# A change to a kernel

A Trainium2 kernel in Tile. Each change is traced through the code before it is run; then its result is given, and at the end why.

## The inputs

From the reference program:

~~~python
D_MODEL = 1024
BATCH = 1
SEQ = 512
DEPTH = 2
SSM_HEAD_DIM = 64
SSM_HEADS = D_MODEL // SSM_HEAD_DIM
SSM_WIDTH = SSM_HEADS * SSM_HEAD_DIM
SSM_GROUPS = 2
SSM_STATE = 128
SSM_CONV = 7
SSM_CHUNK = 128
ATTN_HEAD_DIM = 64
ATTN_HEADS = D_MODEL // ATTN_HEAD_DIM
ATTN_KV_HEADS = ATTN_HEADS // 4
ATTN_WIDTH = ATTN_HEADS * ATTN_HEAD_DIM
KV_WIDTH = ATTN_KV_HEADS * ATTN_HEAD_DIM
WINDOW = 128
ATTN_BLOCK = 128
KEY_SPAN = ATTN_BLOCK + 2 * WINDOW
REL_BUCKETS = 32
REL_MAX_DIST = 128
MIX_WIDTH = SSM_WIDTH + ATTN_WIDTH
D_FF = 256 * ((8 * D_MODEL // 3 + 255) // 256)
FFN_CONV = 3
NORM_EPS = 1e-6
BC_WIDTH = SSM_GROUPS * SSM_STATE
CONV_CH = SSM_WIDTH + 2 * BC_WIDTH
Z_END = SSM_WIDTH
XBC_END = Z_END + CONV_CH
DT_END = XBC_END + 2 * SSM_HEADS
Q_END = DT_END + ATTN_WIDTH
K_END = Q_END + KV_WIDTH
IN_COLS = K_END + KV_WIDTH
kernel_name = "hymba_ssd_swa_convffn_encoder"
_drawn_inputs = setup_inputs
def setup_inputs(seed: int = 0) -> dict:
    key = jax.random.key(seed)
    ks = jax.random.split(key, 20)
    f32 = jnp.float32
    def nrm(k, shape, scale):
        return jax.random.normal(k, shape, f32) * scale
    dt0 = jnp.exp(jax.random.uniform(ks[6], (DEPTH, 2, SSM_HEADS), f32,
                                     math.log(1e-3), math.log(1e-1)))
    return {
        "x": nrm(ks[0], (BATCH, SEQ, D_MODEL), 1.0),
        "rel_bias": nrm(ks[1], (REL_BUCKETS, ATTN_HEADS), 0.5),
        "norm1_w": 1.0 + nrm(ks[2], (DEPTH, D_MODEL), 0.05),
        "w_in": nrm(ks[3], (DEPTH, D_MODEL, IN_COLS), D_MODEL ** -0.5),
        "conv_w": nrm(ks[4], (DEPTH, SSM_CONV, CONV_CH), SSM_CONV ** -0.5),
        "conv_b": nrm(ks[5], (DEPTH, CONV_CH), 0.01),
        "dt_bias": dt0 + jnp.log(-jnp.expm1(-dt0)),
        "a_log": jnp.log(jax.random.uniform(ks[7], (DEPTH, 2, SSM_HEADS), f32, 1.0, 16.0)),
        "d_skip": 1.0 + nrm(ks[8], (DEPTH, SSM_HEADS), 0.1),
        "ssm_norm_w": 1.0 + nrm(ks[9], (DEPTH, SSM_WIDTH), 0.05),
        "attn_sink": nrm(ks[10], (DEPTH, ATTN_HEADS), 0.5),
        "w_out": nrm(ks[11], (DEPTH, MIX_WIDTH, D_MODEL), MIX_WIDTH ** -0.5),
        "norm2_w": 1.0 + nrm(ks[12], (DEPTH, D_MODEL), 0.05),
        "w_up": nrm(ks[13], (DEPTH, D_MODEL, 2 * D_FF), D_MODEL ** -0.5),
        "ffn_conv_w": nrm(ks[14], (DEPTH, FFN_CONV, D_FF), FFN_CONV ** -0.5),
        "ffn_conv_b": nrm(ks[15], (DEPTH, D_FF), 0.01),
        "w_down": nrm(ks[16], (DEPTH, D_FF, D_MODEL), D_FF ** -0.5),
        "final_norm_w": 1.0 + nrm(ks[17], (D_MODEL,), 0.05),
    }
def setup_inputs(seed=0):
    import zlib
    import numpy as np
    out = dict(_drawn_inputs(seed))
    spreads = {}
    factors = {'conv_b': 3.829, 'attn_sink': 8.0, 'ffn_conv_b': 8.0}
    for name, (base, spread) in spreads.items():
        noise = np.random.default_rng([zlib.crc32(name.encode()), seed]).standard_normal(out[name].shape)
        drawn = base * np.exp(spread * noise) if base else spread * noise
        out[name] = __import__('jax').numpy.asarray(drawn.astype(out[name].dtype))
    for name, factor in factors.items():
        out[name] = (out[name] * factor).astype(out[name].dtype)
    return out
~~~

## The kernel

This version passes the check below. Parts that the changes do not touch are left out, as marked.

~~~python
from contextlib import ExitStack
import concourse.bass as bass
import concourse.tile as tile
from concourse import mybir
from concourse._compat import with_exitstack
F32 = mybir.dt.float32
F32R = mybir.dt.float32r
AF = mybir.ActivationFunctionType
ALU = mybir.AluOpType
PSUM = bass.MemoryType.PSUM
DRAM = bass.MemoryType.DRAM
P = 128
L = 512
NT = L // P
D = 1024
KT = D // P
DEPTH = 2
GROUPS = 2
GH = 8
HD = 64
SSM_W = 1024
X0 = 1024
# ... lines 23 to 28 left out
NKV = 4
FF = 2816
FT = FF // P
SPAN = 384
NEG = -1.0e30
EPS = 1e-6
LAG = 2
TAIL = 3
WBUF = 3
RBUF = 3
RATE_A = 1.2
RATE_S = 1.4
# ... lines 41 to 64 left out
):
    nc = tc.nc
    mm, turn128 = nc.tensor.matmul, nc.tensor.transpose
    V, S, G = nc.vector, nc.scalar, nc.gpsimd
    def f(ap):
        return ap.bitcast(F32)
    def pool(name, **kw):
        return tc.tile_pool(name=name, **kw)
# ... lines 73 to 77 left out
    smp = ctx.enter_context(pool("small", bufs=4))
# ... lines 79 to 82 left out
    def nm(s):
        uid[0] += 1
        return f"{s}_{uid[0]}"
    def dense_bank():
        return psd.tile([P, 512], F32, tag="d", name=nm("pd"))
    def small_bank():
        return pss.tile([P, 512], F32, tag="s", name=nm("psm"))
# ... lines 90 to 94 left out
    def take(key):
        idx = order[key]
        with tc.high_priority():
            prep_split(idx + WBUF)
            prep_raw(idx + WBUF + RBUF - 1)
        return splits.pop(key)
    def kcols(w, kt0, nkt, c0, ncol):
        return w[kt0 * P : (kt0 + nkt) * P, c0 : c0 + ncol].rearrange("(k p) c -> p k c", p=P)
    def multi_unit(w, kt0, nkt, cols):
        tot = sum(c[1] for c in cols)
        pieces = []
        off = 0
        for c0, ncol in cols:
            pieces.append((kt0, nkt, c0, ncol, off, tot))
            off += ncol
        return pieces
    def prep_raw(n):
        while pos["raw"] < min(n, len(units)):
            key, (w, pieces) = units[pos["raw"]]
            raw = rawp.tile([P, 1024], F32, tag="raw", name=nm("raw"))
            for kt0, nkt, c0, ncol, off, pitch in pieces:
                dst = raw[:, : nkt * pitch].rearrange("p (k c) -> p k c", k=nkt)
                nc.sync.dma_start(dst[:, :, off : off + ncol], kcols(w, kt0, nkt, c0, ncol))
            raws[key] = raw
            pos["raw"] += 1
    def prep_split(n):
        while pos["split"] < min(n, len(units)):
            prep_raw(pos["split"] + 1)
            key, (w, pieces) = units[pos["split"]]
            used = pieces[0][1] * pieces[0][5]
            raw = raws.pop(key)
            hi = wp.tile([P, 1024], F32R, tag="whi", name=nm("whi"))
            lo = wp.tile([P, 1024], F32R, tag="wlo", name=nm("wlo"))
            S.copy(hi[:, :used], raw[:, :used])
            V.tensor_tensor(lo[:, :used], raw[:, :used], f(hi[:, :used]), ALU.subtract)
            splits[key] = (hi, lo)
            pos["split"] += 1
    def add_unit(key, w, kt0, nkt, cols):
        order[key] = len(units)
        units.append((key, (w, multi_unit(w, kt0, nkt, cols))))
# ... lines 135 to 138 left out
        def pair(name, cols):
            for j in range(2):
                add_unit((i, name, j), wi, 4 * j, 4, cols)
# ... lines 142 to 165 left out
    def tri(name, op, base, cm, step, src):
        t = cp.tile([P, P], F32R, name=name)
        G.affine_select(out=t, in_=src, pattern=[[step, P]], compare_op=op, fill=0.0, base=base, channel_multiplier=cm)
        return t
    x_dram = dp.tile([L, D], F32, name="x_dram")
    def stream_tile():
        return xp.tile([P, D], F32, tag="x4", name=nm("x4"))
    def load_x(src):
        tiles = [stream_tile() for _ in range(NT)]
        for t in range(NT):
            nc.sync.dma_start(tiles[t], src[t * P : (t + 1) * P, :])
        return tiles
    def norm_weight(npool, src):
        wb = npool.tile([P, D], F32, tag="wb", name=nm("wb"), bufs=1 if npool is npool0 else 2)
        nc.sync.dma_start(wb, src.unsqueeze(0).broadcast_to([P, D]))
        return wb
# ... lines 182 to 184 left out
    def load_x0(t):
        for h in range(2):
            hs = slice(512 * h, 512 * h + 512)
            nc.sync.dma_start(x_sb[t][:, hs], x_in[t * P : (t + 1) * P, hs])
# ... lines 189 to 196 left out
    ones = cp.tile([P, P], F32, name="ones")
    G.memset(ones, 1.0)
    warm = cp.tile([P, 1], F32, name="warm")
    S.activation(warm, ones[:, 0:1], AF.Exp)
    ident = cp.tile([P, P], F32, name="ident")
    G.affine_select(out=ident, in_=ones, pattern=[[-1, P]], compare_op=ALU.is_equal, fill=0.0, base=0, channel_multiplier=1)
    mhalf = cp.tile([P, 1], F32, name="mhalf")
    G.memset(mhalf, -0.5)
    def load_toep(g):
        src = table[4 * g : 4 * g + 4].unsqueeze(0).broadcast_to([P, 4, 512])
        nc.gpsimd.dma_start(toep[g].rearrange("h p c -> p h c"), src)
    def setup():
        for dst, row, n, r in ((cprm, crow, 12, DEPTH * 8), (fprm, frow, FT, DEPTH * 4), (nprm, nrow, KT, DEPTH)):
            ps = small_bank()
            pv = ps[:, : n * r].rearrange("p (a b) -> p a b", a=n)
            for j in range(n):
                turn128(pv[:, j, :], row[:, j * P : (j + 1) * P], ident[:r, :r])
            V.tensor_copy(dst, pv)
    def mm3(o, lh, ll, rh, rl, start, stop):
        mm(o, lh, rh, start=start, stop=False)
        mm(o, lh, rl, start=False, stop=False)
        mm(o, ll, rh, start=False, stop=stop)
    def act_tile(dt=F32R):
        return tp.tile([P, 4, L], dt, tag="t8", name=nm("t8"))
    def rstd_of(ss, n, width=1):
        ms = smp.tile([P, width], F32, tag=f"ms{width}", name=nm("ms"))
        G.tensor_scalar(ms, ss, 1.0 / n, EPS, ALU.mult, ALU.add)
        rs = smp.tile([P, width], F32, tag=f"rs{width}", name=nm("rs"))
        G.tensor_tensor(rs, ms, mhalf.broadcast_to([P, width]), ALU.pow)
        return rs
    def norm_token(npool, t, wb, dst):
        xn = npool.tile([P, D], F32, tag="xn", name=nm("xn"), bufs=4)
        ss = smp.tile([P, 2], F32, tag="ss", name=nm("ss"))
        halves = [slice(512 * b, 512 * b + 512) for b in range(2)]
        for b, cs in enumerate(halves):
            sq = xn[:, cs]
            if dst is None and b == 0:
                G.tensor_tensor(sq, x_sb[t][:, cs], wb[:, cs], ALU.mult)
                sq = npool.tile([P, 512], F32, tag="sq", name=nm("sq"), bufs=2)
            S.activation(sq, x_sb[t][:, cs], AF.Square, scale=1.0 / 32.0, accum_out=ss[:, b : b + 1])
        rs = smp.tile([P, 1], F32, tag="rs1", name=nm("rs"))
        G.tensor_scalar(rs, ss[:, 0:1], ss[:, 1:2], EPS, ALU.add, ALU.add)
        G.tensor_tensor(rs, rs, mhalf, ALU.pow)
        for b, cs in enumerate(halves):
            if dst is None:
                if b == 0:
                    S.mul(xn[:, cs], xn[:, cs], rs)
                else:
                    V.scalar_tensor_tensor(xn[:, cs], x_sb[t][:, cs], rs, wb[:, cs], ALU.mult, ALU.mult)
                nc.sync.dma_start(out[t * P : (t + 1) * P, cs], xn[:, cs])
            elif b == 0:
                V.scalar_tensor_tensor(xn[:, cs], x_sb[t][:, cs], rs, wb[:, cs], ALU.mult, ALU.mult)
            else:
                S.mul(xn[:, cs], x_sb[t][:, cs], rs)
                G.tensor_tensor(xn[:, cs], xn[:, cs], wb[:, cs], ALU.mult)
        if dst is None:
            return
        for b in range(2):
            ps = small_bank()
            pv = ps.rearrange("p (k c) -> p k c", k=4)
            for j in range(4):
                kt = 4 * b + j
                turn128(pv[:, j, :], xn[:, kt * P : (kt + 1) * P], ident)
            h, l = dst[b]
            hs, ls = h[:, :, t * P : (t + 1) * P], l[:, :, t * P : (t + 1) * P]
            S.copy(hs, pv)
            V.tensor_tensor(ls, pv, f(hs), ALU.subtract)
    def ws_part(key, j, acts, banks, w=None, sl=slice(0, L)):
        hi, lo = w or take(key + (j,))
        hv = hi.rearrange("p (k c) -> p k c", k=4)
        lv = lo.rearrange("p (k c) -> p k c", k=4)
        ah, al = acts[j]
        for c in range(2):
            cs = slice(c * P, (c + 1) * P)
            for k in range(4):
                mm3(
                    banks[c][:, sl],
                    hv[:, k, cs],
                    lv[:, k, cs],
                    ah[:, k, sl],
                    al[:, k, sl],
                    start=(j == 0 and k == 0),
                    stop=(j == 1 and k == 3),
                )
    def ws_pair(key, acts, parts=1):
        banks = [dense_bank() for _ in range(2)]
        if parts == 1:
            for j in range(2):
                ws_part(key, j, acts, banks)
        else:
            ws = [take(key + (j,)) for j in range(2)]
            n = L // parts
            for p in range(parts):
                for j in range(2):
                    ws_part(key, j, acts, banks, ws[j], slice(p * n, (p + 1) * n))
        return banks
    def bc_last(ap, n):
        return ap.unsqueeze(2).broadcast_to([P, ap.shape[1], n])
    def conv(dst, src, taps, bias, nt):
        half = nt // 2
        S.activation(dst, src, AF.Identity, bias=bias, scale=taps[half])
        for k in range(nt):
            d = k - half
            if d == 0:
                continue
            lo, hi = max(0, -d), min(L, L - d)
            V.scalar_tensor_tensor(dst[:, lo:hi], src[:, lo + d : hi + d], taps[k], dst[:, lo:hi], ALU.mult, ALU.add)
    class Side:
        def __init__(self):
            self.steps = []
            self.credit = 0.0
        def run(self, gen, rate):
            for _ in gen:
                self.credit = min(self.credit + rate, 2.0)
                while self.credit >= 1.0 and self.steps:
                    self.credit -= 1.0
                    self.steps.pop(0)()
        def finish(self):
            while self.steps:
                self.steps.pop(0)()
    hT = [(act_tile(), act_tile()) for _ in range(2)]
    t_le = tri("t_le", ALU.is_ge, 0, -1, 1, ones)
    t_ge = tri("t_ge", ALU.is_ge, 0, 1, -1, ones)
    t_gt = tri("t_gt", ALU.is_gt, 0, 1, -1, ones)
    t_lt = tri("t_lt", ALU.is_gt, 0, -1, 1, ones)
    def bcast(name, src, width):
        t = cp.tile([P, width], F32, name=name)
        nc.scalar.dma_start(t, src.unsqueeze(0).broadcast_to([P, width]))
        return t
    dtb_all = bcast("dtb_all", dt_bias.rearrange("a b c -> (a b c)"), DEPTH * 32)
    alog_all = bcast("alog_all", a_log.rearrange("a b c -> (a b c)"), DEPTH * 32)
    skip_all = bcast("skip_all", d_skip.rearrange("a b -> (a b)"), DEPTH * 16)
    sink_all = bcast("sink_all", attn_sink.rearrange("a b -> (a b)"), DEPTH * 16)
    expa_all = cp.tile([P, DEPTH * 32], F32, name="expa_all")
    S.activation(expa_all, alog_all, AF.Exp)
    cprm = cp.tile([P, 12, DEPTH * 8], F32, name="cprm")
    fprm = cp.tile([P, FT, DEPTH * 4], F32, name="fprm")
    nprm = cp.tile([P, KT, DEPTH], F32, name="nprm")
    table = dp.tile([16, 512], F32, name="table")
    sums = [dp.tile([NT, 32, P], F32, name=f"sums{i}") for i in range(DEPTH)]
    toep = [dp.tile([4, P, 512], F32, name=f"toep{g}") for g in range(NKV)]
    setupx = ctx.enter_context(ExitStack())
    fp0 = setupx.enter_context(pool("setup", bufs=1, reuse_waits="tile", side="right"))
    rb = fp0.tile([32, 32], F32, name="rb")
    oh = fp0.tile([32, 512], F32, name="oh")
    tb = fp0.tile([32, 512], F32, name="tb")
# ... lines 343 to 350 left out
    crow = fp0.tile([DEPTH * 8, 1536], F32, name="crow")
    frow = fp0.tile([DEPTH * 4, FF], F32, name="frow")
    nrow = fp0.tile([DEPTH, SSM_W], F32, name="nrow")
# ... lines 354 to 363 left out
    for i in range(DEPTH):
        side = Side()
        with ExitStack() as mix:
            ep = mix.enter_context(pool(f"mixer_{i}", bufs=1, reuse_waits="tile"))
            def g_ws(key, acts, done):
                banks = [dense_bank() for _ in range(2)]
                for j in range(2):
                    ws_part(key, j, acts, banks)
                    if j == 1:
                        done(banks)
                    yield
            v_sb = ep.tile([P, NT, 256], F32, name=nm("v"))
            run = ep.tile([P, NT, 2, 16], F32, name=nm("run"))
            dts = ep.tile([P, NT, 32], F32, name=nm("dts"))
            ex = ep.tile([P, 6, NT, 16], F32, name=nm("ex"))
            sd = ep.tile([P, 2, NT, 16], F32, name=nm("sd"))
            dtx = ExitStack()
            dtp = dtx.enter_context(pool(f"dt_{i}", bufs=1, reuse_waits="tile"))
            xdt = dtp.tile([P, NT, 32], F32, name=nm("xdt"))
            vw = [take((i, "vdt", j)) for j in range(3)]
            vb = [dense_bank() for _ in range(NT)]
            for t, j in ((t, j) for t in range(NT) for j in range(3)):
                k0, n = ((0, 3), (3, 3), (6, 2))[j]
                hv, lv = (w[:, : n * 288].rearrange("p (k c) -> p k c", k=n) for w in vw[j])
                sl = slice(t * P, (t + 1) * P)
                for k in range(n):
                    kt = k0 + k
                    ah, al = hT[kt // 4]
                    mm3(vb[t][:, :288], ah[:, kt % 4, sl], al[:, kt % 4, sl], hv[:, k], lv[:, k], kt == 0, kt == KT - 1)
                if j == 2:
                    S.copy(v_sb[:, t, :], vb[t][:, :256])
                    V.tensor_tensor(xdt[:, t, :], vb[t][:, 256:288], dtb_all[:, 32 * i : 32 * i + 32], ALU.add)
            def dt_step():
                def et(name, shape, dt=F32):
                    return dtp.tile([P] + shape, dt, name=nm(name))
                sp_e = et("sp_e", [NT, 32])
                sp_w = et("sp_w", [NT, 32])
                sp_w2 = et("sp_w2", [NT, 32])
                sp_a = et("sp_a", [NT, 32])
                V.scalar_tensor_tensor(sp_e, xdt, -1.0, xdt, ALU.mult, ALU.min)
                S.activation(sp_e, sp_e, AF.Exp)
                V.tensor_scalar(sp_w, sp_e, 2.0, None, ALU.add)
                V.reciprocal(sp_w, sp_w)
                V.tensor_tensor(sp_w, sp_w, sp_e, ALU.mult)
                V.tensor_tensor(sp_w2, sp_w, sp_w, ALU.mult)
                V.tensor_scalar(sp_a, sp_w2, 1.0 / 17.0, None, ALU.mult)
                for n in (15, 13, 11, 9, 7, 5, 3):
                    V.scalar_tensor_tensor(sp_a, sp_a, 1.0 / n, sp_w2, ALU.add, ALU.mult)
                V.scalar_tensor_tensor(sp_a, sp_a, 1.0, sp_w, ALU.add, ALU.mult)
                V.tensor_scalar(dts, xdt, 0.0, None, ALU.max)
                V.scalar_tensor_tensor(dts, sp_a, 2.0, dts, ALU.mult, ALU.add)
                adt = sp_e
                V.scalar_tensor_tensor(
                    adt,
                    dts,
                    -1.0,
                    expa_all[:, 32 * i : 32 * i + 32].unsqueeze(1).broadcast_to([P, NT, 32]),
                    ALU.mult,
                    ALU.mult,
                )
                ps = small_bank()
                cum = ps[:, : 6 * 64].rearrange("p (n c h) -> p n c h", n=6, c=NT)
                for n, (m, o) in enumerate(
                    ((f(t_le), 0), (f(t_gt), 0), (f(t_ge), 16), (f(t_lt), 16), (ones, 0), (ones, 16))
                ):
                    mm(cum[:, n], m, adt[:, :, o : o + 16], start=True, stop=True)
                S.activation(ex, cum, AF.Exp)
                for d in range(2):
                    S.copy(run[:, :, d], cum[:, 2 * d])
                psr = small_bank()
                for c in range(NT):
                    turn128(psr[:32, c * P : (c + 1) * P], run[:, c].rearrange("p d h -> p (d h)"), ident)
                runT = dtp.tile([32, NT, P], F32, name=nm("runT"))
                V.tensor_copy(runT, psr[:32].rearrange("p (c l) -> p c l", c=NT))
                nc.gpsimd.dma_start(sums[i].rearrange("c r l -> r c l"), runT)
                V.tensor_tensor(sd[:, 0], ex[:, 1], dts[:, :, 0:16], ALU.mult)
                V.tensor_tensor(sd[:, 1], ex[:, 3], dts[:, :, 16:32], ALU.mult)
            if i == 0:
                setup()
# ... lines 443 to 449 left out
            def k_done(kb):
                for h in range(NKV):
                    r = (h % 2) * HD
                    src = kb[h // 2][r : r + HD, :]
                    for o in (0, HD):
                        S.copy(kst_h[o : o + HD, h], src)
                    for o in (0, HD):
                        V.tensor_tensor(kst_l[o : o + HD, h], src, f(kst_h[r : r + HD, h]), ALU.subtract)
            side.run(g_ws((i, "k"), hT, k_done), 0)
            class Item:
                pass
            def attn_scores(it):
# ... lines 462 to 467 left out
                m4 = smp.tile([P, 4], F32, tag="m4", name=nm("m4"))
                s4 = ap.tile([P, 4, SPAN + 2], F32, tag="s4", name=nm("s4"), bufs=3)
                G.tensor_copy(s4[:, :, w], sink4)
                for h in range(4):
                    ps = small_bank()
                    q = it.qst[h][:, n * P : (n + 1) * P]
                    mm(ps[:, :w], q, kst_h[:, g, it.k0 : it.k0 + w], start=True, stop=False)
                    mm(ps[:, :w], q, kst_l[:, g, it.k0 : it.k0 + w], start=False, stop=True)
                    V.tensor_tensor_reduce(
                        out=s4[:, h, :w],
                        in0=ps[:, :w],
                        in1=it.bias[h // 2][:, h % 2, it.j0 : it.j1],
                        scale=1.0,
                        scalar=sink4[:, h : h + 1],
                        op0=ALU.add,
                        op1=ALU.max,
                        accum_out=m4[:, h : h + 1],
                    )
                nm4 = smp.tile([P, 4], F32, tag="nm4", name=nm("nm4"))
                V.tensor_scalar(nm4, m4, -1.0, None, ALU.mult)
                den = smp.tile([P, 4], F32, tag="den", name=nm("den"))
                for h in range(4):
                    S.activation(
                        s4[:, h, : w + 1], s4[:, h, : w + 1], AF.Exp, bias=nm4[:, h : h + 1], accum_out=den[:, h : h + 1]
                    )
                rd = smp.tile([P, 4], F32, tag="rd", name=nm("rd"))
                V.reciprocal(rd, den)
                for h in range(4):
                    if h % 2:
                        S.mul(s4[:, h, :w], s4[:, h, :w], rd[:, h : h + 1])
                    else:
                        V.tensor_scalar(s4[:, h, :w], s4[:, h, :w], rd[:, h : h + 1], None, ALU.mult)
                it.s4 = s4
            def attn_turn(it):
                it.pts = []
                for b in range(it.w // P):
                    ps = small_bank()
                    for h in range(4):
                        c = ((h % 2) * 2 + h // 2) * P
                        turn128(ps[:, c : c + P], it.s4[:, h, b * P : (b + 1) * P], ident)
                    pt = ap.tile([P, 512], F32, tag="pt", name=nm("pt"), bufs=4)
                    S.copy(pt, ps)
                    it.pts.append(pt)
            def attn_values(it):
                po = small_bank()
                nb = it.w // P
                for b in range(nb):
                    for c in range(2):
                        mm(
                            po[c * HD : (c + 1) * HD, :256],
                            v_sb[:, it.k0 // P + b, it.g * HD : (it.g + 1) * HD],
                            it.pts[b][:, c * 256 : (c + 1) * 256],
                            start=(b == 0),
                            stop=(b == nb - 1),
                        )
                S.copy(it.mix[:, :, it.n * P : (it.n + 1) * P], po[:, :256].rearrange("p (k c) -> p k c", k=2))
            line = []
            def attn_push(it):
                line.append(it)
                k = len(line)
                if k >= LAG + 2 and line[k - LAG - 2]:
                    attn_values(line[k - LAG - 2])
                if k >= LAG + 1 and line[k - LAG - 1]:
                    attn_turn(line[k - LAG - 1])
                if it:
                    attn_scores(it)
            def g_q(g):
                def done(qb):
                    qst = []
                    for h in range(4):
                        q = ap.tile([P, L], F32R, tag="qst", name=nm("q"), bufs=8)
                        r = (h % 2) * HD
                        src = qb[h // 2][r : r + HD, :]
                        S.mul(q[r : r + HD], src, HD ** -0.5)
                        V.scalar_tensor_tensor(
                            q[HD - r : 2 * HD - r], src, HD ** -0.5, f(q[r : r + HD]), ALU.mult, ALU.subtract
                        )
                        qst.append(q)
                    mixA.append(stream_tile().rearrange("p (k c) -> p k c", k=2))
                    items = []
                    for n in range(NT):
                        it = Item()
                        it.g, it.n, it.qst, it.mix = g, n, qst, mixA[g]
                        items.append(it)
                    def first(items=items):
                        bias = []
                        for b in range(2):
                            bt = ap.tile([P, 2, SPAN], F32, tag="bias", name=nm("bias"), bufs=2)
                            src = bass.AP(
                                tensor=toep[g].tensor,
                                offset=toep[g].offset + 2 * b * P * 512 + 127,
                                ap=[[511, P], [P * 512, 2], [1, SPAN]],
                            )
                            nc.gpsimd.dma_start(bt, src)
                            bias.append(bt)
                        if i == 0 and g < NKV - 1:
                            load_toep(g + 1)
                        for it in items:
                            it.bias = bias
                    first()
                    for it in items:
                        side.steps.append(lambda it=it: attn_push(it))
                yield from g_ws((i, f"q{g}"), hT, done)
            turns = []
            def flush():
                while turns:
                    turns.pop(0)()
            def xbc(g, r):
                def stage(banks, cts, dsts):
                    for bank, ct, dst in zip(banks, cts, dsts):
                        prm = cprm[:, ct, 8 * i : 8 * i + 8]
                        conv(dst, bank, [prm[:, k : k + 1] for k in range(7)], prm[:, 7:8], 7)
                    for dst in dsts:
                        S.activation(dst, dst, AF.Silu)
                def bc_done(banks):
                    bT = ep.tile([P, L], F32, tag="xT", name=nm("bT"), bufs=2)
                    cT = ep.tile([P, L], F32, tag="cT", name=nm("cT"), bufs=2)
                    stage(banks, (8 + g, 10 + g), (bT, cT))
                    r.update(bT=bT, cT=cT)
                    turns.append(bc_turn)
                def bc_turn():
                    bT, cT = r["bT"], r["cT"]
                    ps = small_bank()
                    for c in range(NT):
                        turn128(ps[:, c * P : (c + 1) * P], bT[:, c * P : (c + 1) * P], ident)
                    bk = ep.tile([P, L], F32, tag="bk", name=nm("bk"), bufs=2)
                    S.copy(bk, ps)
                    cbf = ep.tile([P, L], F32, tag="cbf", name=nm("cbf"), bufs=2)
                    cbb = ep.tile([P, L], F32, tag="cbb", name=nm("cbb"), bufs=2)
                    ps = small_bank()
                    for c in range(NT):
                        sl = slice(c * P, (c + 1) * P)
                        mm(ps[:, sl], bT[:, sl], cT[:, sl], start=True, stop=True)
                    pv = ps.rearrange("p (c l) -> p c l", c=NT)
                    for dst, m in ((cbf, t_le), (cbb, t_ge)):
                        V.tensor_tensor(
                            dst.rearrange("p (c l) -> p c l", c=NT),
                            pv,
                            f(m).unsqueeze(1).broadcast_to([P, NT, P]),
                            ALU.mult,
                        )
                    r.update(bk=bk, cbf=cbf, cbb=cbb)
                def x_done(b, banks):
                    flush()
                    if b == 0:
                        r["xk"] = act_tile(F32)
                    xk = r["xk"]
                    xTs = [ep.tile([P, L], F32, tag="xT", name=nm("xT"), bufs=2) for _ in range(2)]
                    stage(banks, (4 * g + 2 * b, 4 * g + 2 * b + 1), xTs)
                    for c2, xT in enumerate(xTs):
                        def turn(xT=xT, col=(2 * b + c2) * P):
                            ps = small_bank()
                            for c in range(NT):
                                turn128(ps[:, c * P : (c + 1) * P], xT[:, c * P : (c + 1) * P], ident)
                            S.copy(xk[:, :, col : col + P], ps.rearrange("p (c k) -> p c k", c=NT))
                        turns.append(turn)
                def bc_first(banks):
                    flush()
                    bc_done(banks)
# ... lines 627 to 629 left out
            def g_z(g, r):
                sz = act_tile(F32)
                r["sz"] = sz
                for half in range(2):
                    ws = [take((i, f"z{g}{half}", j)) for j in range(2)]
                    cs = slice(256 * half, 256 * half + 256)
                    for tp in range(2):
                        bank = dense_bank()
                        for t in (2 * tp, 2 * tp + 1):
                            o = bank[:, (t % 2) * 256 : (t % 2) * 256 + 256]
                            sl = slice(t * P, (t + 1) * P)
                            for kt in range(KT):
                                hv, lv = (w.rearrange("p (k c) -> p k c", k=4)[:, kt % 4] for w in ws[kt // 4])
                                ah, al = hT[kt // 4]
                                mm3(o, ah[:, kt % 4, sl], al[:, kt % 4, sl], hv, lv, kt == 0, kt == KT - 1)
                        flush()
                        S.activation(sz[:, 2 * tp : 2 * tp + 2, cs], bank.rearrange("p (t c) -> p t c", t=2), AF.Silu)
                        yield
            mixS = [None, None]
            def ssd_steps(sp, g, r):
                h0 = GH * g
                xk, bk, cT, cbf, cbb = (r[k] for k in ("xk", "bk", "cT", "cbf", "cbb"))
                def s2(tag, bufs):
                    return sp.tile([P, 512], F32, tag=tag, name=nm(tag), bufs=bufs)
                def v3(t):
                    return t.rearrange("p (h c) -> p h c", h=GH)
                def v4(t):
                    return t.rearrange("p (h c) -> p h c", h=4)
                prev = [{}, {}]
                def states(step):
                    for d in range(2):
                        c = step if d == 0 else NT - 1 - step
                        nxt = c + 1 if d == 0 else c - 1
                        xf = s2("xf", 2)
                        V.tensor_tensor(v3(xf), v3(xk[:, c]), bc_last(sd[:, d, c, h0 : h0 + GH], HD), ALU.mult)
                        st = s2("st", 6)
                        if step:
                            G.tensor_tensor(v3(st), v3(prev[d][c]), bc_last(ex[:, 4 + d, c, h0 : h0 + GH], HD), ALU.mult)
                        ps = small_bank()
                        mm(ps, bk[:, c * P : (c + 1) * P], xf, start=True, stop=True)
                        if step:
                            V.tensor_tensor(st, st, ps, ALU.add)
                        else:
                            S.copy(st, ps)
                        prev[d][nxt] = st
                rows, dcb, ems, pys = {}, {}, {}, {}
                def fetch(u):
                    c, hq = u // 2, 2 * g + u % 2
                    rw = sp.tile([P, 2, 4, P], F32, tag="rows", name=nm("rows"), bufs=3)
                    src = bass.AP(
                        tensor=sums[i].tensor,
                        offset=sums[i].offset + (c * 32 + 4 * hq) * P,
                        ap=[[0, P], [16 * P, 2], [1, 4 * P]],
                    )
                    nc.gpsimd.dma_start(rw.rearrange("p d h l -> p d (h l)"), src)
                    rows[u] = rw
                def build(u):
                    c, hh = u // 2, h0 + 4 * (u % 2)
                    dd = s2("dd", 3)
                    cs = slice(c * P, (c + 1) * P)
                    for h in range(4):
                        hs = slice(h * P, (h + 1) * P)
                        S.mul(dd[:, hs], cbf[:, cs], dts[:, c, hh + h : hh + h + 1])
                        V.scalar_tensor_tensor(
                            dd[:, hs], cbb[:, cs], dts[:, c, 16 + hh + h : 17 + hh + h], dd[:, hs], ALU.mult, ALU.add
                        )
                    dcb[u] = dd
                def decay(u):
                    c, hh = u // 2, h0 + 4 * (u % 2)
                    rw = rows.pop(u)
                    V.tensor_tensor(
                        rw, rw, run[:, c, :, hh : hh + 4].unsqueeze(3).broadcast_to([P, 2, 4, P]), ALU.subtract
                    )
                    em = s2("em", 3)
                    V.tensor_tensor(v4(em), rw[:, 0], rw[:, 1], ALU.min)
                    S.activation(em, em, AF.Exp)
                    V.tensor_tensor(em, em, dcb[u], ALU.mult)
                    ems[u] = em
                def inner(u):
                    c, half = u // 2, u % 2
                    if half == 0:
                        pys[c] = small_bank()
                    for h in range(4):
                        hc = (4 * half + h) * HD
                        mm(
                            pys[c][:, hc : hc + HD],
                            ems[u][:, h * P : (h + 1) * P],
                            xk[:, c, hc : hc + HD],
                            start=True,
                            stop=True,
                        )
                ss = smp.tile([P, NT], F32, tag="gss", name=nm("gss"))
                def outer(c):
                    y = s2("y", 2)
                    G.tensor_tensor(v3(y), v3(xk[:, c]), bc_last(skip_all[:, 16 * i + h0 : 16 * i + h0 + GH], HD), ALU.mult)
                    for d in range(2):
                        if c not in prev[d]:
                            continue
                        po = small_bank()
                        mm(po, cT[:, c * P : (c + 1) * P], prev[d][c], start=True, stop=True)
                        yo = s2("yo", 2)
                        V.tensor_tensor(v3(yo), v3(po), bc_last(ex[:, 2 * d, c, h0 : h0 + GH], HD), ALU.mult)
                        G.tensor_tensor(y, y, yo, ALU.add)
                    V.tensor_tensor(y, y, pys[c], ALU.add)
                    sz = r["sz"]
                    V.tensor_tensor(sz[:, c], sz[:, c], y, ALU.mult)
                    S.activation(y, sz[:, c], AF.Square, accum_out=ss[:, c : c + 1])
                def scale():
                    rs = rstd_of(ss, 512, NT)
                    sz = r["sz"]
                    for c in range(NT):
                        S.mul(sz[:, c], sz[:, c], rs[:, c : c + 1])
                    mixS[g] = (act_tile(), act_tile())
                def turn(js):
                    oh_, ol_ = mixS[g]
                    sz = r["sz"]
                    for j in js:
                        wcol = nprm[:, 4 * g + j, i : i + 1]
                        ps = small_bank()
                        for c in range(NT):
                            turn128(ps[:, c * P : (c + 1) * P], sz[:, c, j * P : (j + 1) * P], ident)
                        S.activation(oh_[:, j], ps, AF.Copy, scale=wcol)
                        V.scalar_tensor_tensor(ol_[:, j], ps, wcol, f(oh_[:, j]), ALU.mult, ALU.subtract)
                def step(k):
                    if k + 1 in range(8):
                        fetch(k + 1)
                    if k - 1 in range(NT - 1):
                        states(k - 1)
                    if k - 2 in range(8):
                        inner(k - 2)
                    if k - 1 in range(8):
                        decay(k - 1)
                    c, odd = divmod(k - 2, 2)
                    if odd and c in range(NT):
                        outer(c)
                    if k in range(8):
                        build(k)
                steps = [lambda k=k: step(k) for k in range(-1, 10)]
                steps.append(scale)
                steps += [lambda: turn((0, 1)), lambda: turn((2, 3))]
                return steps
            r0, r1 = {}, {}
            xs0, xs1 = xbc(0, r0), xbc(1, r1)
            dense = [xs0[0], g_q(0), xs0[1], g_q(1), xs0[2], g_q(2), xs1[0], g_q(3), xs1[1], xs1[2]]
            for n, gen in enumerate(dense):
                side.run(gen, RATE_A if n > 1 else 0)
                if n == 7:
                    side.steps += [lambda: attn_push(None)] * (LAG + 1)
            flush()
            side.finish()
# ... lines 780 to 782 left out
            side.steps += ssd_steps(sp, 0, r0)
            side.run(g_z(0, r0), RATE_S)
            side.run(g_z(1, r1), RATE_S)
            mixT = []
            for b in range(2):
                h, l = act_tile(), act_tile()
                for k in range(4):
                    a = mixA[2 * b + k // 2][:, k % 2]
                    S.copy(h[:, k], a)
                    V.tensor_tensor(l[:, k], a, f(h[:, k]), ALU.subtract)
                mixT.append((h, l))
            side.steps += ssd_steps(sp, 1, r1)
            x_sb = load_x(x_in if i == 0 else x_dram)
            def g_out(half):
                banks = [dense_bank() for _ in range(NT)]
                for j in range(6):
# ... lines 799 to 801 left out
                    for t in range(NT):
                        for k in range(2):
                            kt = 2 * j + k
                            ah, al = mixT[kt // 4] if kt < 8 else mixS[0]
                            sl = slice(t * P, (t + 1) * P)
                            mm3(banks[t], ah[:, kt % 4, sl], al[:, kt % 4, sl], hv[:, k], lv[:, k], kt == 0, kt == 11)
                    if j == 5:
                        for t in range(NT):
                            xs = x_sb[t][:, half * 512 : half * 512 + 512]
                            V.tensor_tensor(xs, xs, banks[t], ALU.add)
                    yield
            for half in range(2):
                side.run(g_out(half), RATE_S)
            side.finish()
            spx.close()
        def token_outer(key, nkt, acts, after):
            banks = [(dense_bank(), small_bank()) for _ in range(NT)]
            def part(t, kts, ws):
                sl = slice(t * P, (t + 1) * P)
                for half in range(2):
                    for kt, (hi, lo) in zip(kts, ws):
                        ah, al = acts(kt)
                        cs = slice(512 * half, 512 * half + 512)
                        mm3(banks[t][half], ah[:, sl], al[:, sl], hi[:, cs], lo[:, cs], kt == 0, kt == nkt - 1)
            for kt in range(nkt - TAIL):
                w = take(key + (kt,))
# ... lines 828 to 831 left out
            for t in range(NT):
                part(t, kts, last)
                for half in range(2):
                    xs = x_sb[t][:, half * 512 : half * 512 + 512]
                    V.tensor_tensor(xs, xs, banks[t][half], ALU.add)
                if t:
                    after(t - 1)
            after(NT - 1)
        with ExitStack() as ffn:
# ... lines 841 to 850 left out
            for ft in range(0, FT, 4):
# ... lines 852 to 854 left out
                else:
                    p_sb += [fp.tile([P, L], F32, name=nm("p")) for _ in range(FT - ft)]
            for p in range(FT // 2):
                gb = ws_pair((i, f"g{p}"), h2, 2 if p == 0 else 1)
                sg = []
                for c in range(2):
                    ft = 2 * p + c
                    prm = fprm[:, ft, 4 * i : 4 * i + 4]
                    s = fp.tile([P, L], F32, tag="sg", name=nm("sg"), bufs=4)
# ... lines 864 to 867 left out
                for c in range(2):
                    V.tensor_tensor(p_sb[2 * p + c], sg[c], ub[c], ALU.mult)
            cache = {}
            def p_split(kt):
                if kt not in cache:
                    h = fp.tile([P, L], F32R, tag="ph", name=nm("ph"), bufs=3)
                    l = fp.tile([P, L], F32R, tag="pl", name=nm("pl"), bufs=3)
                    S.copy(h, p_sb[kt])
                    V.tensor_tensor(l, p_sb[kt], f(h), ALU.subtract)
                    cache[kt] = (h, l)
                return cache[kt]
# ... lines 879 to 881 left out
            def after(t):
                norm_token(fp, t, wb, hT)
                if not lastw:
                    nc.sync.dma_start(x_dram[t * P : (t + 1) * P, :], x_sb[t])
            token_outer((i, "dn"), FT, p_split, after)
_INS = [
# ... lines 888 to 890 left out
def _onehot():
    import numpy as np
    starts = (12, 16, 23, 32, 46, 64, 91)
    oh = np.zeros((32, 512), np.float32)
    for m in range(127, 384):
        rel = m - 255
        n = abs(rel)
        b = n if n < 8 else 8 + sum(n >= s for s in starts)
        oh[b + (16 if rel > 0 else 0), m] = 1.0
    return oh
def kernel(**inputs):
# ... lines 902 to 911 left out
    for name, a in given.items():
        arrays[f"in_{name}_dram"] = a
        args.append(nc.dram_tensor(f"in_{name}_dram", a.shape, _mybir.dt.from_np(a.dtype), kind="ExternalInput").ap())
    args.append(nc.dram_tensor("out_0_dram", (L, D), F32, kind="ExternalOutput").ap())
# ... lines 916 to 920 left out
~~~

## The check

Each version is built for the chip and then run in the instruction-level simulator with its race detector on. The run must end, and the outputs must be finite and agree with the reference within bounds. A version can fail by a data race, a semaphore race, a deadlock, NaN or inf, wrong values, a read of memory that it has not written, or a refusal by the build. The simulator fills memory that was never written with NaN and refuses most reads of bytes that still belong to an earlier tile. Tile gives a tile its slot at its first write; tiles of one tag take their slots in the order in which the code first writes them, while other ready work may be reordered; a deadlock over slots is found when the kernel is built. The race detector takes semaphore waits and drains, with what follows from them, as order. Queue order serves between TensorE's matmuls and transposes, except in the row-tile case below; on another engine it does not order a compute instruction's write after an earlier compute instruction's read, whatever the distance. It also counts as data races, when nothing orders them, two engines on one PSUM bank and 32-partition quadrant, reads included; two matmuls from different row tiles of one tiling mode into one bank and quadrant; and two Pool instructions in which different Q7 cores both read or both write the same 16 partitions, the cores being counted from each operand's start partition. A wait on an engine's compute instruction covers its earlier compute instructions. Most reads of SBUF or PSUM bytes last written under another tensor's name are refused, padding included.

## Change 1, to the kernel above

~~~diff
--- before.py
+++ after.py
@@ -319,6 +319,7 @@
     t_ge = tri("t_ge", ALU.is_ge, 0, 1, -1, ones)
     t_gt = tri("t_gt", ALU.is_gt, 0, 1, -1, ones)
     t_lt = tri("t_lt", ALU.is_gt, 0, -1, 1, ones)
+    behind = t_gt.bitcast(mybir.dt.int32)
     def bcast(name, src, width):
         t = cp.tile([P, width], F32, name=name)
         nc.scalar.dma_start(t, src.unsqueeze(0).broadcast_to([P, width]))
@@ -373,12 +374,13 @@
                         done(banks)
                     yield
             v_sb = ep.tile([P, NT, 256], F32, name=nm("v"))
-            run = ep.tile([P, NT, 2, 16], F32, name=nm("run"))
+            own = ep.tile([P, NT, 2, 16], F32, name=nm("own"))
             dts = ep.tile([P, NT, 32], F32, name=nm("dts"))
             ex = ep.tile([P, 6, NT, 16], F32, name=nm("ex"))
             sd = ep.tile([P, 2, NT, 16], F32, name=nm("sd"))
             dtx = ExitStack()
             dtp = dtx.enter_context(pool(f"dt_{i}", bufs=1, reuse_waits="tile"))
+            run = dtp.tile([P, NT, 2, 16], F32, name=nm("run"))
             xdt = dtp.tile([P, NT, 32], F32, name=nm("xdt"))
             vw = [take((i, "vdt", j)) for j in range(3)]
             vb = [dense_bank() for _ in range(NT)]
@@ -428,8 +430,16 @@
                 ):
                     mm(cum[:, n], m, adt[:, :, o : o + 16], start=True, stop=True)
                 S.activation(ex, cum, AF.Exp)
+                V.tensor_scalar(sp_w, dts, 1e-37, None, ALU.max)
+                S.activation(sp_a, sp_w, AF.Ln)
+                S.activation(sp_w2, sp_a, AF.Exp, scale=-1.0)
+                V.tensor_tensor(sp_w, sp_w, sp_w2, ALU.mult)
+                V.scalar_tensor_tensor(sp_a, sp_w, -1.0, sp_a, ALU.add, ALU.add)
                 for d in range(2):
                     S.copy(run[:, :, d], cum[:, 2 * d])
+                V.tensor_tensor(
+                    own.rearrange("p c d h -> p c (d h)"), sp_a, run.rearrange("p c d h -> p c (d h)"), ALU.subtract
+                )
                 psr = small_bank()
                 for c in range(NT):
                     turn128(psr[:32, c * P : (c + 1) * P], run[:, c].rearrange("p d h -> p (d h)"), ident)
@@ -592,21 +602,28 @@
                         turn128(ps[:, c * P : (c + 1) * P], bT[:, c * P : (c + 1) * P], ident)
                     bk = ep.tile([P, L], F32, tag="bk", name=nm("bk"), bufs=2)
                     S.copy(bk, ps)
-                    cbf = ep.tile([P, L], F32, tag="cbf", name=nm("cbf"), bufs=2)
-                    cbb = ep.tile([P, L], F32, tag="cbb", name=nm("cbb"), bufs=2)
+                    cb = ep.tile([P, L], F32, tag="cb", name=nm("cb"), bufs=2)
                     ps = small_bank()
                     for c in range(NT):
                         sl = slice(c * P, (c + 1) * P)
                         mm(ps[:, sl], bT[:, sl], cT[:, sl], start=True, stop=True)
-                    pv = ps.rearrange("p (c l) -> p c l", c=NT)
-                    for dst, m in ((cbf, t_le), (cbb, t_ge)):
-                        V.tensor_tensor(
-                            dst.rearrange("p (c l) -> p c l", c=NT),
-                            pv,
-                            f(m).unsqueeze(1).broadcast_to([P, NT, P]),
-                            ALU.mult,
+                    S.copy(cb, ps)
+                    own_cb = smp.tile([P, NT], F32, tag="own_cb", name=nm("own_cb"))
+                    for c in range(NT):
+                        sl = slice(c * P, (c + 1) * P)
+                        junk = ep.tile([P, P], F32, tag="junk", name=nm("junk"), bufs=2)
+                        V.scalar_tensor_tensor(
+                            junk, ps[:, sl], 1.0, ident, ALU.mult, ALU.mult, accum_out=own_cb[:, c : c + 1]
                         )
-                    r.update(bk=bk, cbf=cbf, cbb=cbb)
+                    skf = ep.tile([P, NT, GH], F32, tag="skf", name=nm("skf"), bufs=2)
+                    V.tensor_tensor(skf, dts[:, :, 16 + GH * g : 16 + GH * g + GH], bc_last(own_cb, GH), ALU.mult)
+                    V.tensor_tensor(
+                        skf,
+                        skf,
+                        skip_all[:, 16 * i + GH * g : 16 * i + GH * g + GH].unsqueeze(1).broadcast_to([P, NT, GH]),
+                        ALU.add,
+                    )
+                    r.update(bk=bk, cb=cb, skf=skf)
                 def x_done(b, banks):
                     flush()
                     if b == 0:
@@ -648,7 +665,7 @@
             mixS = [None, None]
             def ssd_steps(sp, g, r):
                 h0 = GH * g
-                xk, bk, cT, cbf, cbb = (r[k] for k in ("xk", "bk", "cT", "cbf", "cbb"))
+                xk, bk, cT, cb, skf = (r[k] for k in ("xk", "bk", "cT", "cb", "skf"))
                 def s2(tag, bufs):
                     return sp.tile([P, 512], F32, tag=tag, name=nm(tag), bufs=bufs)
                 def v3(t):
@@ -672,7 +689,7 @@
                         else:
                             S.copy(st, ps)
                         prev[d][nxt] = st
-                rows, dcb, ems, pys = {}, {}, {}, {}
+                rows, ems, pys = {}, {}, {}
                 def fetch(u):
                     c, hq = u // 2, 2 * g + u % 2
                     rw = sp.tile([P, 2, 4, P], F32, tag="rows", name=nm("rows"), bufs=3)
@@ -683,27 +700,19 @@
                     )
                     nc.gpsimd.dma_start(rw.rearrange("p d h l -> p d (h l)"), src)
                     rows[u] = rw
-                def build(u):
-                    c, hh = u // 2, h0 + 4 * (u % 2)
-                    dd = s2("dd", 3)
-                    cs = slice(c * P, (c + 1) * P)
-                    for h in range(4):
-                        hs = slice(h * P, (h + 1) * P)
-                        S.mul(dd[:, hs], cbf[:, cs], dts[:, c, hh + h : hh + h + 1])
-                        V.scalar_tensor_tensor(
-                            dd[:, hs], cbb[:, cs], dts[:, c, 16 + hh + h : 17 + hh + h], dd[:, hs], ALU.mult, ALU.add
-                        )
-                    dcb[u] = dd
                 def decay(u):
                     c, hh = u // 2, h0 + 4 * (u % 2)
                     rw = rows.pop(u)
-                    V.tensor_tensor(
-                        rw, rw, run[:, c, :, hh : hh + 4].unsqueeze(3).broadcast_to([P, 2, 4, P]), ALU.subtract
+                    for h in range(4):
+                        for d in range(2):
+                            S.activation(rw[:, d, h], rw[:, d, h], AF.Exp, bias=own[:, c, d, hh + h : hh + h + 1])
+                    V.copy_predicated(
+                        rw[:, 0], behind.unsqueeze(1).broadcast_to([P, 4, P]), rw[:, 1]
                     )
                     em = s2("em", 3)
-                    V.tensor_tensor(v4(em), rw[:, 0], rw[:, 1], ALU.min)
-                    S.activation(em, em, AF.Exp)
-                    V.tensor_tensor(em, em, dcb[u], ALU.mult)
+                    V.tensor_tensor(
+                        v4(em), rw[:, 0], cb[:, c * P : (c + 1) * P].unsqueeze(1).broadcast_to([P, 4, P]), ALU.mult
+                    )
                     ems[u] = em
                 def inner(u):
                     c, half = u // 2, u % 2
@@ -721,7 +730,7 @@
                 ss = smp.tile([P, NT], F32, tag="gss", name=nm("gss"))
                 def outer(c):
                     y = s2("y", 2)
-                    G.tensor_tensor(v3(y), v3(xk[:, c]), bc_last(skip_all[:, 16 * i + h0 : 16 * i + h0 + GH], HD), ALU.mult)
+                    G.tensor_tensor(v3(y), v3(xk[:, c]), bc_last(skf[:, c], HD), ALU.mult)
                     for d in range(2):
                         if c not in prev[d]:
                             continue
@@ -762,8 +771,6 @@
                     c, odd = divmod(k - 2, 2)
                     if odd and c in range(NT):
                         outer(c)
-                    if k in range(8):
-                        build(k)
                 steps = [lambda k=k: step(k) for k in range(-1, 10)]
                 steps.append(scale)
                 steps += [lambda: turn((0, 1)), lambda: turn((2, 3))]
~~~

### Trace

1. Hunks in order.
- H1: `behind`, an int32 view of `t_gt`.
- H2: `own` [P,4,2,16] enters `ep`; `run` moves to `dtp`.
- H3: ln(dt) is formed in `sp_w`, `sp_a`, `sp_w2`; `own = ln dt - run`.
- H4: `cbf`/`cbb` give way to an unmasked `cb`. New are `own_cb` (smp), `junk` and `skf` (ep, bufs=2); the bank `ps` is now read by ScalarE and VectorE.
- H5: `ssd_steps` unpacks `cb`, `skf`.
- H6: `dcb` is dropped.
- H7: `build` goes; `decay` does eight biased Exps in place on `rw`, then `copy_predicated`, then a multiply by `cb`.
- H8: `outer` uses `skf[:, c]`.
- H9: the `build(k)` call goes.

2. H1, the orientation of the masks. With `tri("t_le", is_ge, 0, -1, 1)` the affine value is -p + j, so `t_le[p,j] = 1` for j >= p. `t_ge` has p - j >= 0 and `t_gt` has p - j > 0. This agrees with the passing use: `mm(cum[:, 0], t_le, adt)` gives out[m] = sum over k <= m, an inclusive prefix. `behind[p,j]` is therefore nonzero for p > j. `G.affine_select` writes these bytes under the name `t_gt` before any layer starts. Whether the builder takes an int32 view of a float32r tile as a predicate, the Trainium skill does not say; all three operands start at partition 0, which meets the rule behind NCC_IBIR297.

3. H2, does anything read `run` after `dtp` closes? The printed readers are the new `tensor_tensor` into `own` and `turn128(psr..., run[:, c]...)`, both inside `dt_step`. The old reader in `decay` is removed by H7. `own` lives in `ep` and outlasts the SSD steps. The call of `dt_step` and the closing of `dtx` are not among the printed lines.

4. H3, reuse of the scratch tiles. `sp_w`, `sp_w2` and `sp_a` are last read by the lines that form `dts`; `adt` is `sp_e`, which the new lines leave alone. Tile tracks the write-after-read edges. With a = Ln(w), the result is (w·exp(-a) - 1) + a, one Newton step on the logarithm. For dt near 0.01, a is about -4.6 and exp(-a) about 100, all finite. Even at the clamp, exp(85.2) is 1e37, below the fp32 limit. `own` as [P,4,32] has column d·16+h, which matches `dts[:, :, 0:16]` forward and `16:32` backward. `run` is written by `S.copy` on the lines just above its read.

5. H4, the bank. `S.copy(cb, ps)` and four `V.scalar_tensor_tensor(junk, ps[:, sl], ...)` read the same bank in one tile; Tile serialises same-bank pairs of two engines within a tensor, so the pair is ordered. Each Vector instruction has one PSUM input. `own_cb[p,c]` is the diagonal B_p·C_p of chunk c, if the accumulator sums. Tag `junk` has 2 slots and four write-only tiles per group, each released after its write. `cb` and `skf` are allocated once per group, two groups into 2 slots, held until `ssd_steps`, so no third tile waits. `dts` is written in `dt_step`, whose call is left out. Space falls: two 2 KiB tags ×2 become one, plus 1 KiB of `junk` and 256 B of `skf`, and `dd` (6 KiB) goes.

6. H7 and H8, the arithmetic of the kept entries. `fetch` gives `rw[p,d,h,l] = run[l,c,d,hh+h]`: offset (c·32 + 4·hq)·128, step 16·128 for d. For g=1, u=7: c=3, hq=3, rows 108..111 and 124..127, hh = 8+4 = 12, so row 96+12 matches. After the Exp, `rw[p,d,h,l] = dt_d[p]·exp(run_d[l] - run_d[p])`. For l >= p the forward half stays; for p > l `behind` brings in the backward half. The diagonal keeps dt_f·CB, and the missing dt_b·CB arrives through `skf`, multiplied by x in `outer`. The old diagonal was (dt_f + dt_b)·CB, so the selected values agree.

7. H7, the removed `min`. The passing code ran `V.tensor_tensor(v4(em), rw[:, 0], rw[:, 1], ALU.min)` before `S.activation(em, em, AF.Exp)`. For l > p the forward difference is negative and the backward one positive, and the reverse for l < p, so the exponent was never above 0. The new code exponentiates both halves over all 128×128 entries. Can the discarded half overflow? For d=0, l < p, the argument is run_f[l] - run_f[p] + ln dt[p] = sum over k in l+1..p of A·dt_k, plus ln dt[p]. fp32 exp overflows above 88.7.

8. The numbers. A = exp(a_log) is uniform on 1..16. `xdt` is the projection of a normalised row through `w_in` with scale D^-0.5, roughly N(0,1), plus `dt_bias`. For small dt, softplus(z + b) is about dt0·e^z, with mean about 1.6·dt0, a little less near dt0 = 0.1. With p=127, l=0 the sum has 127 terms: about 127·1.55·A·dt0 = 197·A·dt0. Subtracting about 3 for ln dt, overflow needs A·dt0 above about 0.47.
- dt0 = 0.1, A = 16: sum near 300, overflow.
- dt0 = 0.05, A = 12: about 118, overflow.
- dt0 = 0.01, A = 8: about 16, finite.

dt0 is log-uniform over ln 100 = 4.6. P(dt0 > 0.47/A) = ln(A/4.7)/4.6 for A > 4.7. The integral of ln(A/4.7) from 4.7 to 16 is 16·1.225 - 11.3 = 8.3; divided by 15·4.6 it gives 0.12 per head and direction. Over 64 draws the chance that none overflows is 0.88^64, about 0.0003. So `S.activation(rw[:, d, h], ..., AF.Exp, bias=own...)` writes +inf into `rw` for several heads, very likely already in layer 0.

9. Where the inf goes. In `rw[:, 0]` the overflowing entries have l < p, exactly where `behind` is set, and `copy_predicated` overwrites them with the finite backward values. In `rw[:, 1]` the argument is positive for l > p, where the predicate is 0 and nothing is copied. The copy is a selection, not a product, so no inf·0 forms, and `em` is finite. The inf is still written to SBUF by ScalarE, and `rw[:, 1]` holding it is then read whole as the source of `copy_predicated`. No printed line bounds the exponent between `fetch` and the Exp.

10. Removed `build`: it carried only `dd`. `decay(k-1)` still follows `fetch` of the same unit one step earlier; at k=1, `fetch(2)` makes rows 0, 1, 2 live in 3 slots, and `decay(0)` frees one before `fetch(3)` at k=2. The tail at k=8 is `decay(7)` on the row fetched at k=6.

11. Weighing. No race, stale read or slot cycle follows from steps 3, 5 and 10. The fault certain on every schedule is the unclamped Exp of step 8, which produces inf on the way. Step 9 shows the outputs would stay finite and right if that intermediate were tolerated, which leaves a real chance of a pass. A refusal of the predicate or of `accum_out` at build would come earlier but rests on nothing printed. The forecast is inf in `rw`, met in the first `decay` of an affected head.

Verdict before the run: it produces NaN or inf (chance of passing: 33 in 100).

### Result

The version produced NaN or inf.

~~~text
NonfiniteError: dt.float32@rows_588_3257_set+128:[[1024, 128], [1, 128]]_acted has 391 nonfinite elements, 2.386474609375%
~~~

## Trying a fix

Steps 7 and 8 found it. Offset 128 in a 1024-element row of `rows_588_3257` is `rw[:, 0, 1]`, a forward block written by the biased Exp; 391 of its 128×128 entries, the 2.386 percent shown, are nonfinite. The exponent needs an upper bound before the Exp.

~~~diff
--- before.py
+++ after.py
@@ -706,5 +706,8 @@
                     for h in range(4):
                         for d in range(2):
-                            S.activation(rw[:, d, h], rw[:, d, h], AF.Exp, bias=own[:, c, d, hh + h : hh + h + 1])
+                            V.tensor_scalar(
+                                rw[:, d, h], rw[:, d, h], own[:, c, d, hh + h : hh + h + 1], 60.0, ALU.add, ALU.min
+                            )
+                            S.activation(rw[:, d, h], rw[:, d, h], AF.Exp)
                     V.copy_predicated(
                         rw[:, 0], behind.unsqueeze(1).broadcast_to([P, 4, P]), rw[:, 1]
~~~

Kept entries have exponents of at most about ln dt, a few units, so the bound of 60 leaves them alone; discarded ones reach at most about 1e26 before `copy_predicated` drops them. No tile or byte is added, and Tile orders the eight Vector writes before the Exps. What remains is unproven: the rounding of `ln dt - run`, the predicate's selection and the `accum_out` diagonal could still give wrong values. A pass is likely. Chance of passing: 84 in 100.

The patched version passed the check.

The run confirms that the bound of 60 stops the inf and that the outputs stay right; the patched version was not run on a chip. The patch cures the fault: every exponent is bounded before its Exp. It gives up the bias folded into the eight Exps, and adds eight Vector instructions to each `decay`, which the Exps wait for. The unmasked exponentials and the selection after them remain. No other printed Exp needs a bound.

## Why change 1 failed

The rule that decides the case comes from the check and its message: an activation's nonfinite result on the way fails the version, even where a later line discards it.

Before the change, `V.tensor_tensor(v4(em), rw[:, 0], rw[:, 1], ALU.min)` protected these lines, since it kept the exponent at or below 0.

In the failing version `behind` overwrites every overflowing forward entry and the backward ones are not copied, so by the code only the checker objects (not run on a chip).

The trace in hindsight. Steps 7 and 8 decided it: the removed `min` left the Exp unbounded, and the recount holds (0.12 per draw, 0.88^64 about 0.0003). Step 10 has one slip that did not matter: `step(k)` runs `fetch(k + 1)` and `decay(k - 1)`, so a unit is fetched two steps before its `decay`, not one, as that step's own tail (fetched at k=6, decayed at k=8) shows.

The result settles step 9's doubt: the simulator stops at the activation's own result, before `copy_predicated` discards it. The build accepted the int32 `behind` and `accum_out` (steps 2, 5, 11). The patched version keeps both, and its outputs bear out that `own_cb` sums, in the simulator only. The message does not name the layer. Steps 3 and 5 rested on the left-out call of `dt_step`.

To carry over. When a change moves a mask, `min` or selection from before an Exp to after it, work out how large the exponent can get over the discarded entries too, from the input scales and the full chunk length, and clamp it where the Exp could overflow.
